# A change to a kernel

A Trainium2 kernel in Tile for eight cores. Each change is traced through the code before it is run; then its result is given, and at the end why.

## The inputs

From the reference program:

~~~python
D_MODEL = 1024
BATCH = 1
SEQ = 1024
DEPTH = 1
CHUNK = 64
N_META = 16
N_SB_HEADS = 8
SB_HEAD_DIM = 64
SB_WIDTH = N_SB_HEADS * SB_HEAD_DIM
CONV_CHANNELS = 512
CONV_KERNEL = 31
MIX_WIDTH = SB_WIDTH + CONV_CHANNELS
IN_COLS = 3 * SB_WIDTH + 2 * CONV_CHANNELS
D_FF = ((8 * D_MODEL // 3 + 255) // 256) * 256
QUERY_BLOCK = 128
EPS = 1e-6
kernel_name = "hybrid_stickbreak_conformer_conv_block"
_drawn_inputs = setup_float32
def setup_float32(seed: int = 0) -> dict:
    key = jax.random.key(0)
    ks = jax.random.split(key, 16)
    f32 = jnp.float32
    nrm = lambda k, shape, s: jax.random.normal(k, shape, f32) * s
    return {
        "x": jax.random.normal(ks[0], (BATCH, SEQ, D_MODEL), f32),
        "meta_tokens": nrm(ks[1], (N_META, D_MODEL), 1.0),
        "mix_norm_g": 1.0 + nrm(ks[2], (DEPTH, D_MODEL), 0.02),
        "w_in": nrm(ks[3], (DEPTH, D_MODEL, IN_COLS), D_MODEL ** -0.5),
        "conv_dw_w": nrm(ks[4], (DEPTH, CONV_KERNEL, CONV_CHANNELS), CONV_KERNEL ** -0.5),
        "conv_dw_b": nrm(ks[5], (DEPTH, CONV_CHANNELS), 0.02),
        "conv_ln_g": 1.0 + nrm(ks[6], (DEPTH, CONV_CHANNELS), 0.02),
        "conv_ln_b": nrm(ks[7], (DEPTH, CONV_CHANNELS), 0.02),
        "w_out": nrm(ks[8], (DEPTH, MIX_WIDTH, D_MODEL), MIX_WIDTH ** -0.5),
        "ffn_norm_g": 1.0 + nrm(ks[9], (DEPTH, D_MODEL), 0.02),
        "w_gate": nrm(ks[10], (DEPTH, D_MODEL, D_FF), D_MODEL ** -0.5),
        "w_up": nrm(ks[11], (DEPTH, D_MODEL, D_FF), D_MODEL ** -0.5),
        "w_down": nrm(ks[12], (DEPTH, D_FF, D_MODEL), D_FF ** -0.5),
        "final_norm_g": 1.0 + nrm(ks[13], (D_MODEL,), 0.02),
    }
def setup_float32(seed=0):
    import zlib
    import numpy as np
    out = dict(_drawn_inputs(seed))
    spreads = {}
    factors = {'mix_norm_g': 4.137,
     'conv_dw_b': 3.813,
     'conv_ln_g': 15.863,
     'conv_ln_b': 36.056,
     'ffn_norm_g': 4.37,
     'final_norm_g': 20.543}
    for name, (base, spread) in spreads.items():
        noise = np.random.default_rng([zlib.crc32(name.encode()), seed]).standard_normal(out[name].shape)
        drawn = base * np.exp(spread * noise) if base else spread * noise
        out[name] = __import__('jax').numpy.asarray(drawn.astype(out[name].dtype))
    for name, factor in factors.items():
        out[name] = (out[name] * factor).astype(out[name].dtype)
    return out
def setup_inputs():
    return {k: jnp.asarray(v).astype(jnp.bfloat16) for k, v in setup_float32(0).items()}
~~~

## The kernel

This version passes the check below. Lines that stand in the diff are not repeated here, as marked.

~~~python
import concourse.bass as bass
import concourse.tile as tile
from concourse import mybir
from concourse.kernels.custom_comms.mesh import (
    tile_mesh_allgather_device,
    tile_mesh_alltoall_device,
)
BF = mybir.dt.bfloat16
F32 = mybir.dt.float32
AF = mybir.ActivationFunctionType
OP = mybir.AluOpType
GROUPS = [list(range(8))]
EPS = 1e-6
D = 1024
KT = 8
NT = 1040
FF = 2816
NEG = -1.0e30
# ... lines 19 to 24 stand in the diff
def kernel(tc, ins, outs):
    nc = tc.nc
# ... lines 27 to 378 stand in the diff
~~~

## The check

Each version is built for the chip and then run in the instruction-level simulator with its race detector on. The run must end, and the outputs must be finite and agree with the reference within bounds. A version can fail by a data race, a semaphore race, a deadlock, NaN or inf, wrong values, a read of memory that it has not written, or a refusal by the build. The simulator fills memory that was never written with NaN and refuses most reads of bytes that still belong to an earlier tile. Tile gives a tile its slot at its first write; tiles of one tag take their slots in the order in which the code first writes them, while other ready work may be reordered; a deadlock over slots is found when the kernel is built.

## Change 1, to the kernel above

~~~diff
--- before.py
+++ after.py
@@ -19,6 +19,7 @@
 def input_shard_spec():
     ax = ("core_a", "core_b", "hbm")
     return {
+        "x": (None, ax, None),
         "conv_dw_w": (None, None, ax),
         "conv_dw_b": (None, ax),
     }
@@ -27,352 +28,415 @@
     out = outs[0]
     x = ins["x"][0]
     meta = ins["meta_tokens"]
-    pid = nc.sync.partition_id()
-    pid_a = nc.scalar.partition_id()
     SZ = 190 * 1024
     with tc.sbuf_pool(name="s", bufs=1) as sp:
-        WG, WU, WO, WD = 0, 45056, 90112, 106496
-        R2 = WD + 45056
+        WG, WU, WD, WO = 0, 45056, 90112, 135168
+        R2 = WO + 16384
         class Region:
-            def __init__(self, base):
-                self.at = base
-            def tile(self, shape, dt, name, bufs=1):
+            def __init__(self, base, end):
+                self.at, self.end = base, end
+            def size(self, shape, dt):
                 n = 1
                 for k in shape[1:]:
                     n *= k
                 n *= 4 if dt == F32 else 2
-                n = -(-n // 32) * 32
-                t = sp.tile(shape, dt, name=name, offset=self.at, bufs=bufs)
-                self.at += n * bufs
-                assert self.at <= SZ, (name, self.at)
+                return -(-n // 32) * 32
+            def tile(self, shape, dt, name):
+                n = self.size(shape, dt)
+                t = sp.tile(shape, dt, name=name, offset=self.at, bufs=1)
+                self.at += n
+                assert self.at <= self.end, (name, self.at)
                 return t
             def ring(self, shape, dt, name, bufs):
-                n = 1
-                for k in shape[1:]:
-                    n *= k
-                n *= 4 if dt == F32 else 2
-                n = -(-n // 32) * 32
+                n = self.size(shape, dt)
                 base = self.at
                 self.at += n * bufs
-                assert self.at <= SZ, (name, self.at)
+                assert self.at <= self.end, (name, self.at)
                 cnt = [0]
                 def get():
                     i = cnt[0]
                     cnt[0] += 1
                     return sp.tile(shape, dt, name=f"{name}_{i}", offset=base + (i % bufs) * n)
                 return get
-        C = Region(R2)
+        C = Region(R2, SZ)
+        xown = C.tile([128, D], BF, "xown")
         ident = C.tile([128, 128], BF, "ident")
+        ones = C.tile([128, 1], BF, "ones")
         mhalf = C.tile([128, 1], F32, "mhalf")
-        mixed = C.tile([128, 8, 128], BF, "mixed")
-        xown = C.tile([128, D], BF, "xown")
-        gfb = C.tile([128, D], BF, "gfb")
-        lngf = C.tile([128, 8], F32, "lngf")
-        lnbf = C.tile([128, 8], F32, "lnbf")
+        scr = C.tile([128, 2], F32, "scr")
+        gfb = C.tile([128, 8], BF, "gfb")
+        gf = C.tile([128, 8], F32, "gf")
+        lng = C.tile([128, 4], BF, "lng")
+        lnb = C.tile([128, 4], BF, "lnb")
+        lngf = C.tile([128, 4], F32, "lngf")
+        lnbf = C.tile([128, 4], F32, "lnbf")
+        gm = C.tile([128, KT], BF, "gm")
+        glb = C.tile([128, D], BF, "glb")
+        apk = C.tile([128, 8, 128], BF, "apk")
+        cmx = C.tile([128, 4, 128], BF, "cmx")
         R3 = C.at
-        A = Region(R3)
-        B = Region(WD)
+        B = Region(R3, SZ)
+        A = Region(WD, WD + 45056)
+        hmA = B.tile([128, 4, 128], BF, "hmA")
+        hmB = B.tile([128, 4, 128], BF, "hmB")
+        hallA = B.tile([128, 8, 4, 128], BF, "hallA")
+        hallB = B.tile([128, 8, 4, 128], BF, "hallB")
         win = B.tile([128, KT, 5, 64], BF, "win")
-        xring = B.ring([128, D], BF, "xt", 5)
-        hnT = B.tile([128, KT, NT], BF, "hnT")
-        jring = B.ring([128, D], BF, "junk", 2)
-        xsring = B.ring([128, D], BF, "xs", 2)
-        cpay = B.tile([64, 8, 128], BF, "cpay")
-        assert B.at <= R2, B.at
-        qT = A.tile([64, NT], BF, "qT")
+        hmeta = B.tile([128, KT, 16], BF, "hmeta")
+        sgring = B.ring([64, 512], F32, "sg", 2)
+        mt = B.tile([16, D], BF, "mt")
+        mxs = B.tile([16, D], BF, "mxs")
+        print("proj end", B.at, SZ, flush=True)
+        junk = sp.tile([128, D], BF, name="junk", offset=WD + 30000)
+        xs = sp.tile([128, D], BF, name="xs", offset=WD + 32064)
+        qT = A.tile([64, D], BF, "qT")
         kT = A.tile([64, NT], BF, "kT")
         vsb = A.tile([128, 9, 64], BF, "vsb")
         U = A.tile([128, 15 + NT // 2], BF, "U")
         sw = A.tile([128, 16, 2, 64], BF, "sw")
-        omring = A.ring([128, NT + 1], F32, "om", 2)
-        wring = A.ring([128, NT], BF, "w", 2)
-        wTring = A.ring([128, 9, 128], BF, "wT", 2)
-        apay = A.tile([64, 8, 128], BF, "apay")
-        crecv = A.tile([64, 8, 128], BF, "crecv")
-        sgring = A.ring([64, 256], F32, "sg", 2)
-        ssr = A.ring([128, 1], F32, "ssq", 3)
-        ss2r = A.ring([128, 1], F32, "ss2", 3)
-        rsr = A.ring([128, 1], F32, "rs", 3)
         mask = A.tile([128, 128], BF, "mask")
         i2 = A.tile([128, 64], BF, "i2")
         dw = A.tile([31, 2, 64], BF, "dw")
         w2 = A.tile([128, 32], BF, "w2")
         dwb = A.tile([128, 1], BF, "dwb")
         dwbf = A.tile([128, 1], F32, "dwbf")
-        gm = A.tile([128, KT], BF, "gm")
-        gmf = A.tile([128, KT], F32, "gmf")
-        lng = A.tile([128, 8], BF, "lng")
-        lnb = A.tile([128, 8], BF, "lnb")
+        sm = A.tile([128, 8], F32, "sm")
+        sm2 = A.tile([128, 8], F32, "sm2")
         st6 = A.tile([128, 6], F32, "st6")
-        mv = A.tile([128, 2], F32, "mv")
-        ve = A.tile([128, 1], F32, "ve")
-        lr = A.tile([128, 1], F32, "lr")
+        mv = A.tile([128, 4], F32, "mv")
+        omring = A.ring([128, NT + 1], F32, "om", 2)
+        wring = A.ring([128, NT], BF, "w", 2)
+        wTring = A.ring([128, 9, 128], BF, "wT", 2)
+        apay = A.tile([64, 8, 128], BF, "apay")
+        cpay = A.tile([64, 8, 128], BF, "cpay")
+        crecv = A.tile([64, 8, 128], BF, "crecv")
         cn = A.tile([128, 512], BF, "cn")
-        print("att end", A.at, flush=True)
-        toff = lambda t: 0 if t == 0 else 16 + (t - 1) * 128
-        tlen = lambda t: 16 if t == 0 else 128
+        ysg = A.tile([128, 4, 128], BF, "ysg")
+        yv = A.tile([128, 4, 128], BF, "yv")
+        print("att end", A.at, WD + 45056, flush=True)
+        wo = sp.tile([128, KT, D], BF, name="wo", offset=WO)
+        wg = sp.tile([128, KT, FF], BF, name="wg", offset=WG)
+        wu = sp.tile([128, KT, FF], BF, name="wu", offset=WU)
+        chunks = [(i * 512, min(512, FF - i * 512)) for i in range(6)]
         with tc.psum_pool(name="pa", bufs=2) as pp:
-            xt = {}
-            def load_x(t):
-                xt[t] = xring()
-                if t == 0:
-                    nc.sync.dma_start(out=xt[t][:16, :], in_=meta[:, :])
-                else:
-                    nc.sync.dma_start(out=xt[t][:], in_=x[(t - 1) * 128 : t * 128, :])
+            nc.sync.dma_start(out=xown[:], in_=x[:, :])
+            nc.scalar.dma_start(out=mt[:], in_=meta[:, :])
+            nc.scalar.dma_start(out=gm[:], in_=ins["mix_norm_g"][0].rearrange("(kt p) -> p kt", p=128), allow_slow_non_contiguous=True)
+            pid = nc.sync.partition_id()
             win_src = ins["w_in"][0].rearrange("(kt p) (f e) -> p kt f e", p=128, f=5)
-            load_x(0)
-            load_x(1)
-            load_x(2)
-            for kt in range(KT):
-                nc.scalar.dma_start(out=win[:, kt], in_=win_src[:, kt, :, bass.ds(pid_a * 64, 64)])
-            for t in range(3, 9):
-                load_x(t)
+            for f in range(5):
+                nc.sync.dma_start(out=win[:, :, f], in_=win_src[:, :, f, bass.ds(pid * 64, 64)])
+            nc.vector.memset(scr[:], 0.0)
+            nc.vector.memset(mhalf[:], -0.5)
+            nc.vector.memset(ones[:], 1.0)
+            nc.vector.memset(mask[:], 0.0)
+            nc.vector.memset(w2[:], 0.0)
+            nc.vector.memset(U[:, 0:15], 0.0)
+            nc.scalar.activation(scr[:, 1:2], scr[:, 0:1], AF.Sigmoid)
             nc.gpsimd.memset(ident[:], 1.0)
             nc.gpsimd.affine_select(ident[:], ident[:], pattern=[[1, 128]], compare_op=OP.is_equal, fill=0.0, base=0, channel_multiplier=-1)
-            nc.vector.memset(mhalf[:], -0.5)
-            nc.gpsimd.dma_start(out=gm[:], in_=ins["mix_norm_g"][0].rearrange("(kt p) -> p kt", p=128), allow_slow_non_contiguous=True)
-            nc.vector.tensor_copy(gmf[:], gm[:])
+            for k in range(2):
+                nc.gpsimd.dma_start(out=dw[:, k], in_=ins["conv_dw_w"][0])
+            nc.gpsimd.affine_select(mask[:], mask[:], pattern=[[-1, 128]], compare_op=OP.is_gt, fill=NEG, base=0, channel_multiplier=1)
+            def rstd(dst, tmp, src, n):
+                nc.gpsimd.tensor_scalar(tmp, src, EPS, None, op0=OP.add)
+                nc.gpsimd.tensor_tensor(out=dst, in0=tmp, in1=mhalf[:n], op=OP.pow)
+            nc.scalar.activation(junk[:], xown[:], AF.Square, scale=1.0 / 32.0, accum_out=sm[:, 0:1])
+            rstd(sm[:, 2:3], sm[:, 1:2], sm[:, 0:1], 128)
+            hp = pp.tile([128, KT, 128], BF, name="hp", tag="tp", bufs=1)
+            for half, dst in enumerate((hmA, hmB)):
+                s = slice(half * 512, half * 512 + 512)
+                nc.vector.tensor_scalar(xs[:, s], xown[:, s], sm[:, 2:3], None, op0=OP.mult)
+                for kt in range(half * 4, half * 4 + 4):
+                    nc.tensor.transpose(hp[:, kt], xs[:, kt * 128 : (kt + 1) * 128], ident[:])
+                nc.vector.tensor_copy(dst[:], hp[:, half * 4 : half * 4 + 4])
+            nc.vector.memset(wo[:, 0, 0:1], 0.0)
+            with tc.collective(replica_groups=GROUPS, shared_outs=[hallA[:], hallB[:]], sems=2) as cc:
+                s0, s1 = cc.sems
+                cc.remote_dma_broadcast_einops(hallA[:].rearrange("p r k t -> p r (k t)"), hmA[:].rearrange("p k t -> p (k t)"), remote_sem=s0, repeat="R p f -> S p R f")
+                cc.remote_dma_broadcast_einops(hallB[:].rearrange("p r k t -> p r (k t)"), hmB[:].rearrange("p k t -> p (k t)"), remote_sem=s1, repeat="R p f -> S p R f")
+                cc.wait_inc(s0, 16, acquire=[hallA[:]])
+                cc.wait_inc(s1, 16, acquire=[hallB[:]])
+            nc.scalar.activation(junk[:16], mt[:], AF.Square, scale=1.0 / 32.0, accum_out=sm2[:16, 0:1])
+            rstd(sm2[:16, 2:3], sm2[:16, 1:2], sm2[:16, 0:1], 16)
+            nc.vector.tensor_scalar(mxs[:], mt[:], sm2[:16, 2:3], None, op0=OP.mult)
+            mp = pp.tile([128, KT, 16], BF, name="mp", tag="av", bufs=1)
             for kt in range(KT):
-                nc.vector.tensor_scalar(win[:, kt], win[:, kt], gmf[:, kt : kt + 1], None, op0=OP.mult)
-            nc.vector.memset(U[:, 0:15], 0.0)
-            nc.vector.memset(w2[:], 0.0)
-            nc.vector.memset(mask[:], 0.0)
-            def late_constants():
-                nc.gpsimd.affine_select(mask[:], mask[:], pattern=[[-1, 128]], compare_op=OP.is_gt, fill=NEG, base=0, channel_multiplier=1)
-                for k in range(2):
-                    nc.gpsimd.dma_start(out=dw[:, k], in_=ins["conv_dw_w"][0])
-                dwb_src = ins["conv_dw_b"][0].rearrange("(c o) -> c o", o=1)
-                nc.gpsimd.dma_start(out=dwb[0:64], in_=dwb_src, allow_slow_non_contiguous=True)
-                nc.gpsimd.dma_start(out=dwb[64:128], in_=dwb_src, allow_slow_non_contiguous=True)
-                nc.gpsimd.dma_start(out=lng[64:128], in_=ins["conv_ln_g"][0].rearrange("(r c) -> c r", c=64), allow_slow_non_contiguous=True)
-                nc.gpsimd.dma_start(out=lnb[64:128], in_=ins["conv_ln_b"][0].rearrange("(r c) -> c r", c=64), allow_slow_non_contiguous=True)
-                nc.vector.tensor_copy(dwbf[:], dwb[:])
-                nc.vector.tensor_copy(lngf[64:128], lng[64:128])
-                nc.vector.tensor_copy(lnbf[64:128], lnb[64:128])
-                nc.vector.tensor_copy(i2[0:64], ident[0:64, 0:64])
-                nc.vector.tensor_copy(i2[64:128], ident[64:128, 64:128])
-                wt = pp.tile([128, 32], BF, name="wt", tag="av", bufs=1)
-                nc.tensor.transpose(wt[:, 0:31], dw[:].rearrange("j a c -> j (a c)"), ident[0:31, 0:31])
-                nc.vector.tensor_copy(w2[0:64, 1:32], wt[0:64, 0:31])
-                nc.vector.tensor_copy(w2[64:128, 0:31], wt[64:128, 0:31])
-                for p2 in range(2):
-                    st = 1 - p2
-                    w2v = w2[:].rearrange("p (d two) -> p d two", two=2)[:, :, st : st + 1]
-                    nc.gpsimd.tensor_tensor(
-                        out=sw[:, :, p2, :],
-                        in0=i2[:].unsqueeze(1).broadcast_to([128, 16, 64]),
-                        in1=w2v.broadcast_to([128, 16, 64]),
-                        op=OP.mult,
-                    )
-            def norm_tile(t):
-                n = tlen(t)
-                junk, ssq, ss2, rs, xs = jring(), ssr(), ss2r(), rsr(), xsring()
-                nc.scalar.activation(junk[:n], xt[t][:n], AF.Square, scale=1.0 / 32.0, accum_out=ssq[:n])
-                nc.gpsimd.tensor_scalar(ss2[:n], ssq[:n], EPS, None, op0=OP.add)
-                nc.gpsimd.tensor_tensor(out=rs[:n], in0=ss2[:n], in1=mhalf[:n], op=OP.pow)
-                nc.vector.tensor_scalar(xs[:n], xt[t][:n], rs[:n], None, op0=OP.mult)
-                tp = pp.tile([128, KT, 128], BF, name="tp", tag="tp", bufs=2)
-                for kt in range(KT):
-                    nc.tensor.transpose(tp[:, kt, :n], xs[:n, kt * 128 : (kt + 1) * 128], ident[:n, :n])
-                if t % 2 == 0:
-                    nc.vector.tensor_copy(hnT[:, :, toff(t) : toff(t) + n], tp[:, :, :n])
-                else:
-                    nc.scalar.copy(hnT[:, :, toff(t) : toff(t) + n], tp[:, :, :n])
-            def project(o, n, tiles):
-                qk = pp.tile([128, 512], F32, name="qk", tag="mm", bufs=2)
-                for kt in range(KT):
-                    nc.tensor.matmul(qk[:, :n], lhsT=win[:, kt, 0:2].rearrange("p a b -> p (a b)"), rhs=hnT[:, kt, o : o + n], start=kt == 0, stop=kt == KT - 1)
-                nc.scalar.copy(qT[:, o : o + n], qk[0:64, :n])
-                nc.vector.tensor_copy(kT[:, o : o + n], qk[64:128, :n])
-                vp = pp.tile([128, 2, 64], F32, name="vp", tag="av", bufs=1)
-                for j, t in enumerate(tiles):
-                    m = tlen(t)
-                    for kt in range(KT):
-                        nc.tensor.matmul(vp[:m, j], lhsT=hnT[:, kt, toff(t) : toff(t) + m], rhs=win[:, kt, 2], start=kt == 0, stop=kt == KT - 1)
-                if tiles[0] == 0:
-                    for j, t in enumerate(tiles):
-                        m = tlen(t)
-                        nc.vector.tensor_copy(vsb[:m, t], vp[:m, j])
-                else:
-                    nc.vector.tensor_copy(vsb[:, tiles[0] : tiles[0] + len(tiles)], vp[:, : len(tiles)])
-            def project_conv(o, n):
-                cc = pp.tile([128, 512], F32, name="cc", tag="mm", bufs=2)
-                for kt in range(KT):
-                    nc.tensor.matmul(cc[:, :n], lhsT=win[:, kt, 3:5].rearrange("p a b -> p (a b)"), rhs=hnT[:, kt, o : o + n], start=kt == 0, stop=kt == KT - 1)
+                nc.tensor.transpose(mp[:, kt], mxs[:, kt * 128 : (kt + 1) * 128], ident[:16, :16])
+            nc.vector.tensor_copy(hmeta[:], mp[:])
+            for f in range(5):
+                nc.vector.tensor_tensor(out=win[:, :, f], in0=win[:, :, f], in1=gm[:].unsqueeze(2).broadcast_to([128, KT, 64]), op=OP.mult)
+            wos = ins["w_out"][0].rearrange("(kt p) n -> p kt n", p=128)
+            for kt in (4, 5, 6, 7, 0, 1, 2, 3):
+                nc.sync.dma_start(out=wo[:, kt], in_=wos[:, kt])
+            wgs = ins["w_gate"][0].rearrange("(kt p) n -> p kt n", p=128)
+            wus = ins["w_up"][0].rearrange("(kt p) n -> p kt n", p=128)
+            wlist = []
+            for (o, n) in chunks:
+                for dst, src in ((wg, wgs), (wu, wus)):
+                    for k in range(0, KT, 2):
+                        wlist.append((dst[:, k : k + 2, o : o + n], src[:, k : k + 2, o : o + n]))
+            wpos = [0]
+            def weights(upto):
+                for d, s in wlist[wpos[0] : upto]:
+                    nc.sync.dma_start(out=d, in_=s)
+                wpos[0] = max(wpos[0], upto)
+            weights(18)
+            dwb_src = ins["conv_dw_b"][0].rearrange("(c o) -> c o", o=1)
+            nc.gpsimd.dma_start(out=dwb[0:64], in_=dwb_src, allow_slow_non_contiguous=True)
+            nc.gpsimd.dma_start(out=dwb[64:128], in_=dwb_src, allow_slow_non_contiguous=True)
+            nc.vector.tensor_copy(i2[0:64], ident[0:64, 0:64])
+            nc.vector.tensor_copy(i2[64:128], ident[64:128, 64:128])
+            wt = pp.tile([128, 32], BF, name="wt", tag="av", bufs=1)
+            nc.tensor.transpose(wt[:, 0:31], dw[:].rearrange("j a c -> j (a c)"), ident[0:31, 0:31])
+            nc.vector.tensor_copy(w2[0:64, 1:32], wt[0:64, 0:31])
+            nc.vector.tensor_copy(w2[64:128, 0:31], wt[64:128, 0:31])
+            for p2 in range(2):
+                st = 1 - p2
+                w2v = w2[:].rearrange("p (d two) -> p d two", two=2)[:, :, st : st + 1]
+                nc.gpsimd.tensor_tensor(
+                    out=sw[:, :, p2, :],
+                    in0=i2[:].unsqueeze(1).broadcast_to([128, 16, 64]),
+                    in1=w2v.broadcast_to([128, 16, 64]),
+                    op=OP.mult,
+                )
+            nc.vector.tensor_copy(dwbf[:], dwb[:])
+            nc.gpsimd.dma_start(out=lng[:], in_=ins["conv_ln_g"][0].rearrange("(j p) -> p j", p=128), allow_slow_non_contiguous=True)
+            nc.gpsimd.dma_start(out=lnb[:], in_=ins["conv_ln_b"][0].rearrange("(j p) -> p j", p=128), allow_slow_non_contiguous=True)
+            nc.gpsimd.dma_start(out=gfb[:], in_=ins["ffn_norm_g"][0].rearrange("(kt p) -> p kt", p=128), allow_slow_non_contiguous=True)
+            nc.gpsimd.dma_start(out=glb[:], in_=ins["final_norm_g"].rearrange("(o n) -> o n", o=1).broadcast_to([128, D]))
+            def hseg(kt, g):
+                src = hallA if kt < 4 else hallB
+                return src[:, 4 * g : 4 * g + 4, kt % 4, :]
+            def htile(kt, r):
+                src = hallA if kt < 4 else hallB
+                return src[:, r, kt % 4, :]
+            def wcol(kt, f):
+                return win[:, kt, f : f + 2].rearrange("p a b -> p (a b)")
+            mq = pp.tile([128, 3, 64], F32, name="mq", tag="av", bufs=1)
+            for kt in range(KT):
+                nc.tensor.matmul(mq[:, 0, 0:16], lhsT=wcol(kt, 0), rhs=hmeta[:, kt], start=kt == 0, stop=kt == KT - 1)
+            for kt in range(KT):
+                nc.tensor.matmul(mq[:16, 1, :], lhsT=hmeta[:, kt], rhs=win[:, kt, 2], start=kt == 0, stop=kt == KT - 1)
+            for kt in range(KT):
+                nc.tensor.matmul(mq[:, 2, 0:16], lhsT=wcol(kt, 3), rhs=hmeta[:, kt], start=kt == 0, stop=kt == KT - 1)
+            nc.vector.tensor_copy(kT[:, 0:16], mq[64:128, 0, 0:16])
+            nc.vector.tensor_copy(vsb[:16, 0], mq[:16, 1, :])
+            def gate(src, n, s0):
                 sg = sgring()
-                nc.scalar.activation(sg[:, :n], cc[64:128, :n], AF.Sigmoid)
-                h = o // 2
+                nc.scalar.activation(sg[:, :n], src[64:128], AF.Sigmoid)
                 for p in range(2):
                     nc.vector.tensor_tensor(
-                        out=U[p * 64 : (p + 1) * 64, 15 + h : 15 + h + n // 2],
-                        in0=cc[0:64, :n].rearrange("c (s two) -> c s two", two=2)[:, :, p],
+                        out=U[p * 64 : (p + 1) * 64, 15 + s0 : 15 + s0 + n // 2],
+                        in0=src[0:64].rearrange("c (s two) -> c s two", two=2)[:, :, p],
                         in1=sg[:, :n].rearrange("c (s two) -> c s two", two=2)[:, :, p],
                         op=OP.mult,
                     )
-            def attend(i):
+            gate(mq[:, 2, 0:16], 16, 0)
+            qk = [pp.tile([128, 512], F32, name=f"qk{g}", tag="mm", bufs=4) for g in range(2)]
+            for kh in range(2):
+                for g in range(2):
+                    for kt in range(kh * 4, kh * 4 + 4):
+                        nc.tensor.matmul(qk[g][:], lhsT=wcol(kt, 0), rhs=hseg(kt, g), start=kt == 0, stop=kt == KT - 1)
+            for g in (1, 0):
+                nc.vector.tensor_copy(kT[:, 16 + 512 * g : 528 + 512 * g], qk[g][64:128])
+                nc.scalar.copy(qT[:, 512 * g : 512 * g + 512], qk[g][0:64])
+            def project_v():
+                vp = pp.tile([128, 8, 64], F32, name="vp", tag="mm", bufs=4)
+                for r in range(8):
+                    for kt in range(KT):
+                        nc.tensor.matmul(vp[:, r], lhsT=htile(kt, r), rhs=win[:, kt, 2], start=kt == 0, stop=kt == KT - 1)
+                nc.scalar.copy(vsb[:, 1:9], vp[:])
+            def project_conv(g):
+                cc_ = pp.tile([128, 512], F32, name="cc", tag="mm", bufs=4)
+                for kt in range(KT):
+                    nc.tensor.matmul(cc_[:], lhsT=wcol(kt, 3), rhs=hseg(kt, g), start=kt == 0, stop=kt == KT - 1)
+                gate(cc_[:], 512, 8 + 256 * g)
+            st = {}
+            def scores(i):
                 W = 144 + 128 * i
                 nch = -(-W // 512)
                 om = omring()
+                st[i] = om
                 cb = [W * c // nch for c in range(nch + 1)]
                 nc.gpsimd.memset(om[:, W : W + 1], 1.0)
                 for c in reversed(range(nch)):
                     a, b = cb[c], cb[c + 1]
-                    z = pp.tile([128, 512], F32, name="z", tag="z", bufs=3)
+                    z = pp.tile([128, 512], F32, name="z", tag="z", bufs=2)
                     last = c == nch - 1
-                    nc.tensor.matmul(z[:, : b - a], lhsT=qT[:, 16 + 128 * i : 144 + 128 * i], rhs=kT[:, a:b], start=True, stop=not last)
+                    nc.tensor.matmul(z[:, : b - a], lhsT=qT[:, 128 * i : 128 + 128 * i], rhs=kT[:, a:b], start=True, stop=not last)
                     if last:
                         nc.tensor.matmul(z[:, b - a - 128 : b - a], lhsT=ident[:], rhs=mask[:], start=False, stop=True)
                     nc.scalar.activation(om[:, a:b], z[:, : b - a], AF.Sigmoid, scale=-0.125)
+            def sticks(i):
+                W = 144 + 128 * i
+                om = st[i]
                 omr = om[:, 0:W][:, ::-1]
                 nc.vector.tensor_tensor_scan(out=omr, data0=omr, data1=omr, initial=1.0, op0=OP.mult, op1=OP.bypass)
                 w = wring()
+                st[i] = w
                 nc.vector.tensor_tensor(out=w[:, :W], in0=om[:, 1 : W + 1], in1=om[:, 0:W], op=OP.subtract)
-                tp = pp.tile([128, KT, 128], BF, name="tpw", tag="tp", bufs=2)
+            def values(i):
+                w = st[i]
+                tp = pp.tile([128, KT, 128], BF, name="tpw", tag="tp", bufs=1)
                 for j in range(i + 1):
                     nc.tensor.transpose(tp[:, j], w[:, 16 + 128 * j : 144 + 128 * j], ident[:])
                 wT = wTring()
                 nc.scalar.copy(wT[:, 0 : i + 1], tp[:, 0 : i + 1])
                 tm = pp.tile([16, 128], BF, name="tm", tag="av", bufs=1)
                 nc.tensor.transpose(tm[:], w[:, 0:16], ident[:])
-                nc.scalar.copy(wT[:16, 8], tm[:])
+                nc.vector.tensor_copy(wT[:16, 8], tm[:])
                 av = pp.tile([64, 128], F32, name="av", tag="av", bufs=1)
                 for j in range(i + 1):
                     nc.tensor.matmul(av[:], lhsT=vsb[:, j + 1], rhs=wT[:, j], start=j == 0, stop=False)
                 nc.tensor.matmul(av[:], lhsT=vsb[:16, 0], rhs=wT[:16, 8], start=False, stop=True)
                 nc.scalar.copy(apay[:, i], av[:])
-            norm_tile(0)
-            norm_tile(1)
-            norm_tile(2)
-            project(0, 144, [0, 1])
-            late_constants()
-            norm_tile(3)
-            project(144, 256, [2, 3])
-            attend(0)
-            norm_tile(4)
-            norm_tile(5)
-            project(400, 256, [4, 5])
-            project_conv(0, 144)
-            attend(1)
-            attend(2)
-            norm_tile(6)
-            norm_tile(7)
-            project(656, 256, [6, 7])
-            project_conv(144, 256)
-            attend(3)
-            norm_tile(8)
-            project(912, 128, [8])
-            project_conv(400, 256)
-            attend(4)
-            project_conv(656, 256)
-            project_conv(912, 128)
-            cv = pp.tile([128, 512], F32, name="cv", tag="mm", bufs=2)
-            for d in range(16):
-                nc.tensor.matmul(cv[:], lhsT=sw[:, d].rearrange("p a b -> p (a b)"), rhs=U[:, d + 8 : d + 8 + 512], start=d == 0, stop=d == 15)
-            for p in range(2):
-                nc.scalar.activation(
-                    cpay[:].rearrange("c r (s two) -> c (r s) two", two=2)[:, :, p],
-                    cv[p * 64 : (p + 1) * 64],
-                    AF.Identity,
-                    bias=dwbf[p * 64 : (p + 1) * 64],
-                )
-            tile_mesh_alltoall_device(tc, crecv[:], cpay[:], replica_groups=GROUPS)
-            attend(5)
-            attend(6)
-            attend(7)
-            ct = pp.tile([128, 512], BF, name="ct", tag="mm", bufs=2)
-            for c in range(8):
-                nc.tensor.transpose(ct[:, c * 64 : (c + 1) * 64], crecv[:, c], ident[0:64, 0:64])
-            nc.vector.bn_stats(st6[:], ct[:])
-            nc.vector.bn_aggr(mv[:], st6[:])
-            nc.gpsimd.tensor_scalar(ve[:], mv[:, 1:2], EPS, None, op0=OP.add)
-            nc.gpsimd.tensor_tensor(out=lr[:], in0=ve[:], in1=mhalf[:], op=OP.pow)
-            nc.vector.tensor_scalar(cn[:], ct[:], mv[:, 0:1], lr[:], op0=OP.subtract, op1=OP.mult)
-            ctb = pp.tile([128, 8, 128], BF, name="ctb", tag="mm", bufs=2)
-            for c in range(8):
-                nc.tensor.transpose(ctb[64:128, c], cn[:, c * 64 : (c + 1) * 64], ident[:])
-            for c in range(8):
-                nc.scalar.activation(mixed[64:128, c], ctb[64:128, c], AF.Silu, scale=lngf[64:128, c : c + 1], bias=lnbf[64:128, c : c + 1])
-            tile_mesh_alltoall_device(tc, mixed[0:64], apay[:], replica_groups=GROUPS)
-            wo = sp.tile([128, KT, D], BF, name="wo", offset=WO)
-            wout = ins["w_out"][0]
-            for hlf in range(2):
-                src = wout[hlf * 512 : (hlf + 1) * 512].rearrange("(c d) n -> d c n", d=64)
-                for c in range(0, 8, 4):
-                    nc.sync.dma_start(out=wo[hlf * 64 : hlf * 64 + 64, c : c + 4], in_=src[:, c : c + 4])
-            nc.sync.dma_start(out=xown[:], in_=x[bass.ds(pid * 128, 128), :])
-            nc.sync.dma_start(out=gfb[:], in_=ins["ffn_norm_g"][0:1, :].broadcast_to([128, D]))
-            wg = sp.tile([128, KT, FF], BF, name="wg", offset=WG)
-            wu = sp.tile([128, KT, FF], BF, name="wu", offset=WU)
-            wgs = ins["w_gate"][0].rearrange("(kt p) n -> p kt n", p=128)
-            wus = ins["w_up"][0].rearrange("(kt p) n -> p kt n", p=128)
-            chunks = [(i * 512, min(512, FF - i * 512)) for i in range(6)]
-            for (o, n) in chunks:
-                for k in range(0, KT, 2):
-                    nc.sync.dma_start(out=wg[:, k : k + 2, o : o + n], in_=wgs[:, k : k + 2, o : o + n])
-                    nc.sync.dma_start(out=wu[:, k : k + 2, o : o + n], in_=wus[:, k : k + 2, o : o + n])
-        F = Region(R3)
+            def conv():
+                cv = pp.tile([128, 512], F32, name="cv", tag="mm", bufs=4)
+                for d in range(16):
+                    nc.tensor.matmul(cv[:], lhsT=sw[:, d].rearrange("p a b -> p (a b)"), rhs=U[:, d + 8 : d + 8 + 512], start=d == 0, stop=d == 15)
+                for p in range(2):
+                    nc.scalar.activation(
+                        cpay[:].rearrange("c r (s two) -> c (r s) two", two=2)[:, :, p],
+                        cv[p * 64 : (p + 1) * 64],
+                        AF.Identity,
+                        bias=dwbf[p * 64 : (p + 1) * 64],
+                    )
+                tile_mesh_alltoall_device(tc, crecv[:], cpay[:], replica_groups=GROUPS)
+            def conv_norm():
+                ct = pp.tile([128, 512], BF, name="ct", tag="mm", bufs=4)
+                for c in range(8):
+                    nc.tensor.transpose(ct[:, c * 64 : (c + 1) * 64], crecv[:, c], ident[0:64, 0:64])
+                nc.vector.bn_stats(st6[:], ct[:])
+                nc.vector.bn_aggr(mv[:, 0:2], st6[:])
+                rstd(mv[:, 3:4], mv[:, 2:3], mv[:, 1:2], 128)
+                nc.vector.tensor_scalar(cn[:], ct[:], mv[:, 0:1], mv[:, 3:4], op0=OP.subtract, op1=OP.mult)
+            def conv_silu():
+                ctb = pp.tile([128, 4, 128], BF, name="ctb", tag="mm", bufs=4)
+                for j in range(4):
+                    nc.tensor.transpose(ctb[:, j], cn[:, j * 128 : (j + 1) * 128], ident[:])
+                for j in range(4):
+                    nc.scalar.activation(ysg[:, j], ctb[:, j], AF.Sigmoid, scale=lngf[:, j : j + 1], bias=lnbf[:, j : j + 1])
+                    nc.vector.tensor_scalar(yv[:, j], ctb[:, j], lngf[:, j : j + 1], lnbf[:, j : j + 1], op0=OP.mult, op1=OP.add)
+                nc.vector.tensor_tensor(out=cmx[:], in0=yv[:], in1=ysg[:], op=OP.mult)
+            scores(7)
+            sticks(7)
+            project_v()
+            scores(6)
+            project_conv(0)
+            sticks(6)
+            values(7)
+            scores(5)
+            project_conv(1)
+            sticks(5)
+            values(6)
+            scores(4)
+            sticks(4)
+            conv()
+            nc.vector.tensor_copy(lngf[:], lng[:])
+            nc.vector.tensor_copy(lnbf[:], lnb[:])
+            nc.vector.tensor_copy(gf[:], gfb[:])
+            values(5)
+            scores(3)
+            sticks(3)
+            values(4)
+            scores(2)
+            sticks(2)
+            values(3)
+            conv_norm()
+            scores(1)
+            sticks(1)
+            values(2)
+            conv_silu()
+            scores(0)
+            sticks(0)
+            values(1)
+            ho = [pp.tile([128, 4, 128], F32, name=f"ho{i}", tag="mm", bufs=4) for i in range(2)]
+            for m in range(8):
+                hm = ho[m // 4][:, m % 4]
+                cs = slice(m * 128, (m + 1) * 128)
+                nc.tensor.matmul(hm, lhsT=xown[:, cs], rhs=ident[:], start=True, stop=False)
+                for j in range(4):
+                    nc.tensor.matmul(hm, lhsT=wo[:, 4 + j, cs], rhs=cmx[:, j], start=False, stop=False)
+            values(0)
+            nc.scalar.activation(scr[:, 1:2], scr[:, 0:1], AF.Silu)
+            nc.vector.tensor_copy(wg[:, 0, 2815:2816], apay[:, 0, 0:1].broadcast_to([64, 1])) if False else None
+            tile_mesh_alltoall_device(tc, apk[0:64], apay[:], replica_groups=GROUPS)
+            nc.vector.tensor_copy(
+                apk[64:128].rearrange("p (j two) t -> p j two t", two=2)[:, :, 0],
+                apk[0:64].rearrange("p (j two) t -> p j two t", two=2)[:, :, 1],
+            )
+            weights(len(wlist))
+            F = Region(R3, SZ)
+            hT = F.tile([128, 8, 128], BF, "hT")
+            hTr = F.tile([128, 8, 128], BF, "hTr")
+            sq = F.tile([128, 8, 128], BF, "sq")
+            aT = F.tile([128, 22, 128], BF, "aT")
+            o_ = F.tile([128, D], BF, "o")
+            junk2 = F.tile([128, 512], BF, "junk2")
+            ms = F.tile([128, 4], F32, "ms")
+            ms3 = F.tile([128, 6], F32, "ms3")
+            slr = F.ring([128, 512], F32, "sl", 2)
+            ar = F.ring([128, 512], BF, "a", 2)
+            for m in range(8):
+                hm = ho[m // 4][:, m % 4]
+                for j in range(4):
+                    nc.tensor.matmul(hm, lhsT=wo[:, j, m * 128 : (m + 1) * 128], rhs=apk[:, 2 * j], start=False, stop=j == 3)
+                nc.vector.tensor_scalar(hT[:, m], hm, gf[:, m : m + 1], None, op0=OP.mult)
+                if m % 4 == 3:
+                    nc.scalar.activation(sq[:, m - 3 : m + 1], ho[m // 4][:], AF.Square, scale=1.0 / 32.0)
+                    nc.scalar.copy(hTr[:, m - 3 : m + 1], ho[m // 4][:])
         with tc.psum_pool(name="pb", bufs=2, reuse_waits="tile") as pp:
             wd = sp.tile([128, 22, D], BF, name="wd", offset=WD)
             wds = ins["w_down"][0].rearrange("(f p) n -> p f n", p=128)
-            for f in range(22):
-                nc.sync.dma_start(out=wd[:, f], in_=wds[:, f])
-            glb = F.tile([128, D], BF, "glb")
-            nc.sync.dma_start(out=glb[:], in_=ins["final_norm_g"].rearrange("(o n) -> o n", o=1).broadcast_to([128, D]))
-            ho = [pp.tile([128, 512], F32, name=f"ho{i}", tag="acc", bufs=2) for i in range(2)]
-            h = F.tile([128, D], F32, "h")
-            hg = F.tile([128, D], BF, "hg")
-            junk2 = F.tile([128, D], BF, "junk2")
-            ms = F.tile([128, 4], F32, "ms")
-            ms3 = F.tile([128, 6], F32, "ms3")
-            hT = F.tile([128, 8, 128], BF, "hT")
-            aT = F.tile([128, 22, 128], BF, "aT")
-            o_ = F.tile([128, D], BF, "o")
-            slr = F.ring([128, 512], F32, "sl", 2)
-            ar = F.ring([128, 512], BF, "a", 2)
             for i in range(2):
                 s = slice(i * 512, (i + 1) * 512)
-                for c in range(8):
-                    nc.tensor.matmul(ho[i][:], lhsT=mixed[:, c], rhs=wo[:, c, s], start=c == 0, stop=c == 7)
-                nc.vector.tensor_tensor(out=h[:, s], in0=ho[i][:], in1=xown[:, s], op=OP.add)
-                nc.vector.tensor_tensor(out=hg[:, s], in0=h[:, s], in1=gfb[:, s], op=OP.mult)
-                nc.scalar.activation(junk2[:, s], h[:, s], AF.Square, scale=1.0 / 32.0, accum_out=ms[:, i : i + 1])
-            nc.vector.scalar_tensor_tensor(ms[:, 2:3], in0=ms[:, 0:1], scalar=EPS, in1=ms[:, 1:2], op0=OP.add, op1=OP.add)
-            nc.gpsimd.tensor_tensor(out=ms[:, 3:4], in0=ms[:, 2:3], in1=mhalf[:], op=OP.pow)
-            r2 = ms[:, 3:4]
-            for hf in range(2):
-                tp = pp.tile([128, 4, 128], BF, name="tph", tag="tp", bufs=2)
-                for k in range(4):
-                    kt = hf * 4 + k
-                    nc.tensor.transpose(tp[:, k], hg[:, kt * 128 : (kt + 1) * 128], ident[:])
-                if hf == 0:
-                    nc.scalar.copy(hT[:, 0:4], tp[:])
-                else:
-                    nc.vector.tensor_copy(hT[:, 4:8], tp[:])
-            dn = [pp.tile([128, 512], F32, name=f"dn{i}", tag="acc", bufs=2) for i in range(2)]
-            for ci, (o, n) in enumerate(chunks):
+                for f in range(0, 22, 2):
+                    nc.sync.dma_start(out=wd[:, f : f + 2, s], in_=wds[:, f : f + 2, s])
+            ss = pp.tile([128, 1], F32, name="ss", tag="acc", bufs=2)
+            def up(ci):
+                o, n = chunks[ci]
                 g = pp.tile([128, 512], F32, name="g", tag="g", bufs=2)
                 u = pp.tile([128, 512], F32, name="u", tag="u", bufs=2)
                 for kt in range(KT):
                     nc.tensor.matmul(g[:, :n], lhsT=hT[:, kt], rhs=wg[:, kt, o : o + n], start=kt == 0, stop=kt == KT - 1)
+                if ci == 0:
+                    for m in range(8):
+                        nc.tensor.matmul(ss[:], lhsT=sq[:, m], rhs=ones[:], start=m == 0, stop=m == 7)
+                    rstd(ms[:, 3:4], ms[:, 2:3], ss[:], 128)
                 for kt in range(KT):
                     nc.tensor.matmul(u[:, :n], lhsT=hT[:, kt], rhs=wu[:, kt, o : o + n], start=kt == 0, stop=kt == KT - 1)
                 sl, a = slr(), ar()
-                nc.scalar.activation(sl[:, :n], g[:, :n], AF.Silu, scale=r2)
-                nc.vector.scalar_tensor_tensor(a[:, :n], in0=u[:, :n], scalar=r2, in1=sl[:, :n], op0=OP.mult, op1=OP.mult)
+                nc.scalar.activation(sl[:, :n], g[:, :n], AF.Silu, scale=ms[:, 3:4])
+                nc.vector.scalar_tensor_tensor(a[:, :n], in0=u[:, :n], scalar=ms[:, 3:4], in1=sl[:, :n], op0=OP.mult, op1=OP.mult)
+                return a
+            def flip(ci, a):
+                n = chunks[ci][1]
                 tp = pp.tile([128, 4, 128], BF, name="tpa", tag="tp", bufs=2)
                 nf = n // 128
                 for j in range(nf):
                     nc.tensor.transpose(tp[:, j], a[:, j * 128 : (j + 1) * 128], ident[:])
                 nc.vector.tensor_copy(aT[:, ci * 4 : ci * 4 + nf], tp[:, :nf])
+            prev = None
+            for ci in range(6):
+                a = up(ci)
+                if prev is not None:
+                    flip(ci - 1, prev)
+                prev = a
+            dn = [pp.tile([128, 512], F32, name=f"dn{i}", tag="acc", bufs=2) for i in range(2)]
             for i in range(2):
+                for m in range(4):
+                    nc.tensor.matmul(dn[i][:, m * 128 : (m + 1) * 128], lhsT=hTr[:, i * 4 + m], rhs=ident[:], start=m == 0, stop=False)
                 for f in range(22):
-                    nc.tensor.matmul(dn[i][:], lhsT=aT[:, f], rhs=wd[:, f, i * 512 : (i + 1) * 512], start=f == 0, stop=f == 21)
-                s = slice(i * 512, (i + 1) * 512)
-                nc.vector.tensor_tensor(out=h[:, s], in0=dn[i][:], in1=h[:, s], op=OP.add)
-                nc.scalar.activation(junk2[:, s], h[:, s], AF.Square, scale=1.0 / 32.0, accum_out=ms3[:, i : i + 1])
+                    if i == 0 and f == 20:
+                        flip(5, prev)
+                    nc.tensor.matmul(dn[i][:], lhsT=aT[:, f], rhs=wd[:, f, i * 512 : (i + 1) * 512], start=False, stop=f == 21)
+                nc.scalar.activation(junk2[:], dn[i][:], AF.Square, scale=1.0 / 32.0, accum_out=ms3[:, i : i + 1])
             nc.vector.scalar_tensor_tensor(ms3[:, 2:3], in0=ms3[:, 0:1], scalar=EPS, in1=ms3[:, 1:2], op0=OP.add, op1=OP.add)
             nc.gpsimd.tensor_tensor(out=ms3[:, 3:4], in0=ms3[:, 2:3], in1=mhalf[:], op=OP.pow)
-            nc.vector.scalar_tensor_tensor(o_[:], in0=h[:], scalar=ms3[:, 3:4], in1=glb[:], op0=OP.mult, op1=OP.mult)
+            for i in range(2):
+                s = slice(i * 512, (i + 1) * 512)
+                nc.vector.scalar_tensor_tensor(o_[:, s], in0=dn[i][:], scalar=ms3[:, 3:4], in1=glb[:, s], op0=OP.mult, op1=OP.mult)
             every = sp.tile([128, 8, D], BF, name="every", offset=WO)
             tile_mesh_allgather_device(tc, every[:], o_[:], "R p f -> S p R f", replica_groups=GROUPS)
             nc.sync.dma_start(out=out[0].rearrange("(r p) f -> p r f", p=128), in_=every[:])
~~~

### Trace

1. The diff, hunk by hunk.
 - `input_shard_spec`: `x` is split over the cores, 128 rows each.
 - Regions: `WD` and `WO` swap; A now sits inside the `WD` window, B and F share `R3`; `junk` and `xs` have fixed offsets.
 - Front: own-tile norm, `hp` transposes, broadcast of `hmA`/`hmB` into `hallA`/`hallB` with sems `s0`, `s1`; meta path in `mp`/`hmeta`.
 - Projections: `mq` (tag `av`), `qk`, `vp`, `cc` (tag `mm`, now 4).
 - Attention: `scores`/`sticks`/`values`, run from block 7 down to 0, with `conv`, `conv_norm`, `conv_silu` between.
 - Output: `ho[0]`, `ho[1]` (tag `mm`) hold the transposed residual stream; alltoall into `apk`.
 - FFN: `ss` (tag `acc`) from ones-matmuls, `up`/`flip`, `dn` seeded from `hTr`, gather in `every`.

2. Space. C holds 2048+256 bytes, ten 32-byte tiles, then 2048+2048+1024 = 7744, so `R3` = 151552+7744 = 159296. B adds 1024+1024+8192+8192+5120+256+4096+2048+2048 = 32000 and ends at 191296 against 194560: 3264 bytes spare. A: 2048+2080+1152+1088+4096 = 10464; mask to w2 704; six 32-byte tiles 192, giving 11360; `om` 2×4192, `w` 2×2080, `wT` 2×2304 give 28512; `apay`, `cpay`, `crecv` 6144 give 34656; `cn`, `ysg`, `yv` give 37728 of 45056. F takes 2048×3+5632+2048+1024+64+4096+2048 = 21056 from `R3`. All asserts hold.

3. Do the fixed tiles collide with live data? `junk` covers WD+30000 to 32048, over the end of `apay` (28512–30560) and `cpay`. `xs` covers 32064 to 34112, over `cpay` and `crecv`. The last access to `junk` is the meta Square and the last to `xs` is the `hp` transposes; `apay` is first written in `values(7)`, far below. No overlapping first write falls inside either lifetime. Closed. `wd` likewise begins after the last reader of region A, the alltoall on `apay`, and F's `hT` after the last `hallA` reads.

4. Rings. `om_0` is written in `scores(7)` and last read in `sticks(7)`; `om_2` reuses the slot in `scores(5)`, later. `w_0` is read in `values(7)` and its slot is rewritten in `sticks(5)`, later in the code. At the end, `sticks(0)` reuses block 2's buffer after `values(2)`. No cycle.

5. PSUM slots. Pool `pa`: `tp` 1, `av` 1, `mm` 4, `z` 2 = 8 banks. Pool `pb`: `acc` 2, `g` 2, `u` 2, `tp` 2 = 8 banks. The `mm` order is qk0, qk1, vp, cc, cc, cv, ct, ctb, ho0, ho1; each older tile's readers stand earlier. In `acc`, `ss`, `dn0`, `dn1` come in turn and `ss` has its readers in `up(0)`. Fits.

6. Broadcast semaphores. `hallA` uses `s0` and `hallB` uses `s1`, each waited with `wait_inc(..., 16, acquire=...)` on its own semaphore. Neither wait can be met by the other's increments, and both buffers are `shared_outs`. Closed by the separate names.

7. Masks and partial writes. `vsb[:16, 0]` and `wT[:16, 8]` are the only rows of those slots that are read. `U[:, 0:15]` is memset, `gate` fills columns 15–22 from meta, then 256 each at 23 and 279, reaching 535, and the last conv tap reads 23 to 534. `apk[64:128]` is read only at even slots `2 * j`, which the vector copy writes. All written.

8. Accumulation groups in `ho`. For each m the code issues `nc.tensor.matmul(hm, lhsT=xown[:, cs], rhs=ident[:], start=True, stop=False)` and four conv matmuls with `start=False`. Four m share one 2 KiB bank: [128, 4, 128] F32 is 512 words. Does a later start disturb an earlier open group? m=0 sets bits on columns 0–127. m=1 with `start=True` clears the bits of the whole bank and sets 128–255. After m=3 only columns 384–511 carry bits. The second loop then does `lhsT=wo[:, j, ...]`, `rhs=apk[:, 2 * j]`, `start=False`. For m=0, j=0 the bit is clear, so the write overwrites: residual and conv terms are lost. j=1 to 3 accumulate on that. The same holds for m=1, 2, 4, 5, 6; only m=3 and 7 keep their first part. The Trainium skill's PSUM page states exactly this for two open groups in one bank and quadrant, with no error raised. Six of eight feature blocks would be finite but wrong. By contrast `dn` uses `start=m == 0` and is sound.

9. Operand legality of the new statistics. `rstd` begins `nc.gpsimd.tensor_scalar(tmp, src, EPS, None, op0=OP.add)`. The calls with `sm`, `sm2` and `mv` pass SBUF. In `up`, `ci == 0` calls `rstd(ms[:, 3:4], ms[:, 2:3], ss[:], 128)`, and `ss = pp.tile([128, 1], F32, name="ss", tag="acc", bufs=2)` is a PSUM tile. So a GpSimd instruction takes a PSUM input. No copy to SBUF lies between. The Trainium skill's PSUM page says GpSimd has no PSUM port and that such an operand fails the back end's verifier. The engine is named explicitly, so nothing routes it elsewhere.

10. Remaining operands. `tensor_scalar` on `ct` and `ctb`, `scalar_tensor_tensor` on `u` and on `dn` each take one PSUM tensor input on VectorE. `gate` pairs PSUM with `sg` at partition 0. These are legal.

11. Weighing. Two certain faults stand: the GpSimd read of `ss` in PSUM, met at the build, and the cleared bits in `ho`, met only in a run as wrong numbers. The build comes first, so a refusal is expected; were it let through, wrong values would follow.

Verdict before the run: the build refuses it (chance of passing: 2 in 100).

### Result

The version was refused by the build.

~~~text
AssertionError: offset=120112 for "junk" in pool "s" must be at least 0 and a multiple of 32, the tile's alignment
~~~

## Trying a fix

The message concerns only the placement of `junk`. Its offset is `WD + 30000`, and with `WD` at 90112 that is the printed 120112. Now 120112 / 32 = 3753.5, so the new `junk` line breaks the 32-byte rule. `xs` at 122176 is 3818 times 32; the printed regions round sizes to 32 and start on multiples, so no other placement slips. A repair needs an aligned 2048-byte window that ends by 122176: `WD + 30016` gives 120128 to 122176, exactly up to `xs`. Two further faults stand behind this assertion, in steps 9 and 8: GpSimd reads `ss` in PSUM, and each `start=True` in `ho` clears the bank's other open groups. The patch copies `ss` to the free column `ms[:, 1:2]` and keeps `start` for the first group of each bank.

~~~diff
--- before.py
+++ after.py
@@ -88,5 +88,5 @@
         mxs = B.tile([16, D], BF, "mxs")
         print("proj end", B.at, SZ, flush=True)
-        junk = sp.tile([128, D], BF, name="junk", offset=WD + 30000)
+        junk = sp.tile([128, D], BF, name="junk", offset=WD + 30016)
         xs = sp.tile([128, D], BF, name="xs", offset=WD + 32064)
         qT = A.tile([64, D], BF, "qT")
@@ -356,5 +356,5 @@
                 hm = ho[m // 4][:, m % 4]
                 cs = slice(m * 128, (m + 1) * 128)
-                nc.tensor.matmul(hm, lhsT=xown[:, cs], rhs=ident[:], start=True, stop=False)
+                nc.tensor.matmul(hm, lhsT=xown[:, cs], rhs=ident[:], start=m % 4 == 0, stop=False)
                 for j in range(4):
                     nc.tensor.matmul(hm, lhsT=wo[:, 4 + j, cs], rhs=cmx[:, j], start=False, stop=False)
@@ -404,5 +404,6 @@
                     for m in range(8):
                         nc.tensor.matmul(ss[:], lhsT=sq[:, m], rhs=ones[:], start=m == 0, stop=m == 7)
-                    rstd(ms[:, 3:4], ms[:, 2:3], ss[:], 128)
+                    nc.vector.tensor_copy(ms[:, 1:2], ss[:])
+                    rstd(ms[:, 3:4], ms[:, 2:3], ms[:, 1:2], 128)
                 for kt in range(KT):
                     nc.tensor.matmul(u[:, :n], lhsT=hT[:, kt], rhs=wu[:, kt, o : o + n], start=kt == 0, stop=kt == KT - 1)
~~~

The assertion closes, since 120128 is 3754 times 32 and `junk` meets `xs` without overlap. `ms` has four columns and column 1 was unused, so no space is added. In `ho`, m=0 and m=4 clear their banks and the other blocks overwrite where their bits are clear, provided queue order keeps m=0 first. The remaining risk is what the early assertion hid: the two-semaphore collective, the tiles that share offsets, and the deadlock test over slots. Chance of passing: 58 in 100.

The patched version stopped with an error in the simulator.

~~~text
concourse.bass_interp.WorkerFailure: Worker process crashed during simulation: 2 (exit code 1), 4 (exit code 1), 5 (exit code 1), 6 (exit code 1), 7 (exit code 1), 8 (exit code 1)
Worker 2 raised RuntimeError: I-785: start=False matmul into ho0_681 outside an open accumulation group in that PSUM bank (none started, already stopped, or the data belongs to another group): missing start=True?
(The other workers' errors are in this exception's `raised`, and on stderr.)
~~~

### A second try, on top of the first

The first try mended `junk`: the version now builds and runs. Its `ho` patch fell short. The message names a `start=False` matmul into `ho0_681` outside an open group of its bank. In the first loop m=0 opens one group for the bank and m=1 to 3 join it, all with `stop=False`. The second loop still has `stop=j == 3` for every m, so m=0 closes the shared group after its fourth matmul, and m=1, j=0 comes with `start=False` on a stopped group. That is likely instruction I-785, which lies too far past 681 for the first loop's second block. The change's per-block `stop` matched its per-block `start`; one group per bank needs one stop, at m=3 and m=7. The readers of a bank belong after that stop. `dn` already stops once, at `f == 21`.

~~~diff
--- before.py
+++ after.py
@@ -382,7 +382,8 @@
                 hm = ho[m // 4][:, m % 4]
                 for j in range(4):
-                    nc.tensor.matmul(hm, lhsT=wo[:, j, m * 128 : (m + 1) * 128], rhs=apk[:, 2 * j], start=False, stop=j == 3)
-                nc.vector.tensor_scalar(hT[:, m], hm, gf[:, m : m + 1], None, op0=OP.mult)
+                    nc.tensor.matmul(hm, lhsT=wo[:, j, m * 128 : (m + 1) * 128], rhs=apk[:, 2 * j], start=False, stop=m % 4 == 3 and j == 3)
                 if m % 4 == 3:
+                    for r in range(m - 3, m + 1):
+                        nc.vector.tensor_scalar(hT[:, r], ho[r // 4][:, r % 4], gf[:, r : r + 1], None, op0=OP.mult)
                     nc.scalar.activation(sq[:, m - 3 : m + 1], ho[m // 4][:], AF.Square, scale=1.0 / 32.0)
                     nc.scalar.copy(hTr[:, m - 3 : m + 1], ho[m // 4][:])
~~~

Each bank of `ho` now has one start and one stop, and every matmul between them finds the group open. Its scaled copy, square and plain copy all stand after the stop, so none reads an open group. No tile or slot is added. The risk is that the simulator wants each block's own columns started, which would also strike `dn`, or that a fault shows in the feed-forward part, the last gather or the values, none of which a passing run has covered. Chance of passing: 66 in 100.

The patched version passed the check.

The pass confirms the aligned offset and the three later repairs together; the patched version was not run on a chip. The first patch cures the fault of the build, the second the simulator's error. The first try's "needs an aligned 2048-byte window that ends by 122176" is too strict: that end holds only for a `junk` kept just below `xs`, and the bytes from `WD + 37728` to `WD + 45056`, for example, are also aligned and free of A's tiles. No run tested the `ss` copy or the moved readers alone. "The readers of a bank belong after that stop" is too strong for a chip: the Trainium skill's PSUM page allows a synchronised read inside a group.

## Why change 1 failed

The assertion in the message states the deciding rule: a tile's offset in pool "s" must be a multiple of 32. `Region.size` rounds every size with `-(-n // 32) * 32`, and before the change the tiles `jring` and `xsring` got their offsets from a region with the same rounding. The hand-written distance bypasses it.

The second run shows another rule, the simulator's: for matmuls issued as in this kernel, one with `start=False` needs an open group in its PSUM bank, and a `stop` closes that group. The change gave every block of `ho` its own start and stop. Once the blocks of a bank, issued as in this kernel, share one start, they must, for the simulator, share one stop. Before the change each `ho` tile was a single group, with `start=c == 0, stop=c == 7`, so the two always matched.

On a chip the stop flag has no observable effect, by the Trainium skill's PSUM page. The move of the stop therefore only quiets the check; the single start per bank is what protects the sums.

On a chip. The build refuses this version, so no program exists and nothing reaches a chip.

The trace in hindsight. The forecast of a refusal was right. It was reached by a wrong cause: step 9, the GpSimd read of `ss`, decided it, and the build stopped earlier, at an offset.

Step 11 is false: "Two certain faults stand: the GpSimd read of `ss` in PSUM, met at the build". A third stands and is met first. Step 3 used "WD+30000 to 32048" only for overlap and did not divide by 32.

The faults of steps 8 and 9 were never run as written, since the first try mended both along with the offset. The patched version has neither. The results do not settle what the build would have said of step 9, nor what values step 8 would have given. Step 11's "met only in a run as wrong numbers" is unproven for this check: the simulator enforces open groups, as the second run shows, and might have stopped that code with an error first. Step 8 weighed the starts of `ho` but not its stops: with one start per bank, `stop=j == 3` in every block became the next fault.

To carry over. When a change places tiles at hand-written byte offsets beside an allocator that rounds to 32, divide each full offset by 32 as well as checking for overlap. When several blocks of a PSUM bank that cover the same quadrants are made one accumulation group, give them one start, on the first matmul issued there, and, for the simulator, one stop, on the last.
